# A change to a kernel

A Trainium2 kernel in raw Bass. Each change is traced through the code before it is run; then its result is given, and at the end why.

## The inputs

From the reference program:

~~~python
D_MODEL = 1024
BATCH = 1
SEQ = 512
DEPTH = 1
CTX_LEN = 256
GRID_W = 64
N_HEADS = 16
N_KV_HEADS = 4
GROUP = N_HEADS // N_KV_HEADS
HEAD_DIM = D_MODEL // N_HEADS
ATTN_WIDTH = N_HEADS * HEAD_DIM
KV_WIDTH = N_KV_HEADS * HEAD_DIM
WINDOW = 128
Q_BLOCK = 128
ROPE_BASE = 10000.0
CONV_WIDTH = D_MODEL
CONV_SIZE = 3
N_EXPERTS = 16
EXPERT_FF = D_MODEL
CAPACITY_FACTOR = 2
N_MOD = 6
IN_WIDTH = ATTN_WIDTH + 2 * KV_WIDTH + 3 * CONV_WIDTH + 2 * D_MODEL
EPS = 1e-6
NEG_INF = -1e30
GMLP_WIDTH = 768
GMLP_GROUPS = 4
GMLP_GROUP_DIM = GMLP_WIDTH // GMLP_GROUPS
GMLP_CHUNK = 128
HEAD_DIM_2 = 64
HEADS_PER_GROUP = 4
DILATED_GROUPS = ((128, 1), (512, 4), (2048, 16))
N_ATTN_GROUPS = 3
N_ATTN_HEADS = N_ATTN_GROUPS * HEADS_PER_GROUP
ATTN_WIDTH_2 = N_ATTN_HEADS * HEAD_DIM_2
ATTN_OUT_WIDTH = HEADS_PER_GROUP * HEAD_DIM_2
ATTN_BLOCK = 128
ROPE_THETA = 500000.0
ROT_DIM = HEAD_DIM_2 // 4
N_BRANCHES = 2
D_FF = 2816
CONV_WIDTH_2 = 3
_drawn_inputs = setup_inputs
def setup_inputs(seed=0):
    out = dict(first_inputs(seed))
    for name, value in second_inputs(seed + 1).items():
        if name != "x":
            out[name + "_2"] = value
    return out
def setup_inputs(seed=0):
    import zlib
    import numpy as np
    out = dict(_drawn_inputs(seed))
    spreads = {}
    factors = {'ctx': 3.696,
     'norm1_g': 5.212,
     'attn_sink': 8.0,
     'norm2_g': 6.415,
     'mix_norm_g_2': 4.801,
     'gmlp_norm_g_2': 8.0,
     'ffn_norm_g_2': 11.121,
     'conv_b_2': 31.946,
     'final_norm_g_2': 8.07}
    for name, (base, spread) in spreads.items():
        noise = np.random.default_rng([zlib.crc32(name.encode()), seed]).standard_normal(out[name].shape)
        drawn = base * np.exp(spread * noise) if base else spread * noise
        out[name] = jnp.asarray(drawn.astype(out[name].dtype))
    for name, factor in factors.items():
        out[name] = (out[name] * factor).astype(out[name].dtype)
    return out
~~~

## The kernel

This version passes the check below. Parts that the changes do not touch are left out, as marked.

~~~python
from contextlib import ExitStack
import numpy as np
import concourse.bass as bass
from concourse import mybir
P = 128
T = 512
D = 1024
L = 256
NE = 16
CAP = 64
FF = 2816
F32 = mybir.dt.float32
F32R = mybir.dt.float32r
BF16 = mybir.dt.bfloat16
I32 = mybir.dt.int32
ALU = mybir.AluOpType
ACT = mybir.ActivationFunctionType
AX = mybir.AxisListType
TWO_PI_INV = 0.15915494309189535
MAGIC = 12582912.0
C_COS, C_SIN, C_IOTA, C_FREQ, C_SIGN, C_ID = 0, 512, 1024, 1088, 1089, 1090
C_END = C_ID + 128
M_PREV, M_NEXT, M_ID = 0, 128, 256
M_END1 = 384
M2_0, M2_1, M2_2 = 0, 516, 644
M_END2 = 772
def two_pi_parts():
    parts, rest = [], 2.0 * np.pi
    for shift in (9, 21, 33):
        p = np.floor(rest * 2.0**shift) / 2.0**shift
        parts.append(float(p))
        rest -= p
    parts.append(float(np.float32(rest)))
    return parts
class Queues:
    def __init__(self, nc, ctx):
        self.nc = nc
        self.eng = {"pe": nc.tensor, "act": nc.scalar, "dve": nc.vector, "pool": nc.gpsimd, "sp": nc.sync}
        self.items = {k: [] for k in self.eng}
        self.sem = {k: ctx.enter_context(nc.semaphore(f"s_{k}")) for k in ("pe", "act", "dve", "pool")}
        self.count = {k: 0 for k in self.sem}
        self.seen = {k: {} for k in self.eng}
        self.ctx = ctx
        self.n_sems = 0
    def wait(self, e, tokens):
        for t in tokens:
            if t is None:
                continue
            if isinstance(t, list):
                self.wait(e, t)
                continue
            name, sem, value = t
            if self.seen[e].get(name, 0) >= value:
                continue
            self.seen[e][name] = value
            self.items[e].append(lambda sem=sem, value=value, e=e: self.eng[e].wait_ge(sem, value))
    def op(self, e, fn, *tokens, inc=True):
        self.wait(e, tokens)
        if inc:
            self.count[e] += 1
            sem = self.sem[e]
            self.items[e].append(lambda: fn(self.eng[e]).then_inc(sem, 1))
            return (e, sem, self.count[e])
        self.items[e].append(lambda: fn(self.eng[e]))
        return None
    def new_sem(self, name):
        return [name, self.ctx.enter_context(self.nc.semaphore(name)), 0]
    def dma(self, e, out, in_, s, *tokens):
        self.wait(e, tokens)
        s[2] += 16
        value, sem = s[2], s[1]
        self.items[e].append(lambda: self.eng[e].dma_start(out, in_).then_inc(sem, 16))
        return (s[0], sem, value)
    def load(self, out, in_, token):
        self.items["sp"].append(lambda: self.eng["sp"].dma_start(out, in_).then_inc(token[1], 16))
    def emit(self, e):
        for f in self.items[e]:
            f()
def build(nc, a, out):
    with ExitStack() as top:
        q = Queues(nc, top)
        sc = ExitStack()
        def sb(name, cols, dt=F32, stack=top, parts=P):
            return stack.enter_context(nc.sbuf_tensor(name, [parts, cols], dt))
        ps = top.enter_context(nc.psum_tensor("ps", [P, 8 * 512], F32))
        def bank(b, lo=0, hi=512):
            return ps[:, b * 512 + lo:b * 512 + hi]
        free = {b: None for b in range(8)}
        def mm(o, l, r, start, stop, *tokens, inc=False):
            return q.op("pe", lambda e: e.matmul(o, l, r, start=start, stop=stop, skip_group_check=True),
                        *tokens, inc=inc)
        def tr(o, i, ident, *tokens, inc=False):
            return q.op("pe", lambda e: e.transpose(o, i, ident), *tokens, inc=inc)
        def act(o, i, f, *tokens, bias=None, scale=None, accum=None):
            kw = {}
            if bias is not None:
                kw["bias"] = bias
            if scale is not None:
                kw["scale"] = scale
            if accum is not None:
                kw["accum_out"] = accum
            return q.op("act", lambda e: e.activation(o, i, f, **kw), *tokens)
        def tt(o, x, y, op, *tokens, e="dve"):
            return q.op(e, lambda g: g.tensor_tensor(o, x, y, op), *tokens)
        def ts(o, x, s1, s2, op0, op1, *tokens, e="dve"):
            return q.op(e, lambda g: g.tensor_scalar(o, x, s1, s2, op0, op1), *tokens)
        def ts1(o, x, s1, op0, *tokens, e="dve"):
            return q.op(e, lambda g: g.tensor_scalar(o, x, s1, None, op0), *tokens)
        def stt(o, x, s, y, op0, op1, *tokens):
            return q.op("dve", lambda g: g.scalar_tensor_tensor(o, x, s, y, op0, op1), *tokens)
        def cp(o, x, *tokens, e="dve"):
            return q.op(e, lambda g: g.tensor_copy(o, x), *tokens)
        NS = 4
# ... lines 114 to 117 left out
        class Slab:
            def __init__(self, src, nk, cols, slot, after):
                self.src, self.nk, self.cols, self.slot = src, nk, cols, slot
                self.after = after
                sem = slot[1]
                sem[2] += 16
                self.token = (sem[0], sem[1], sem[2])
                self.raw = slot[0][:, 0:nk * cols].rearrange("p (k n) -> p k n", n=cols)
                self.released = None
                self.split = None
                self.steps = prepare_steps(self)
        def slab(src, nk, cols, pool=None, after=None):
            use = pool or slots
            s = Slab(src, nk, cols, use[slab.n % len(use)], after)
            slab.n += 1
            last = slab.last.get(s.slot[1][0])
            s.prev = last
            slab.last[s.slot[1][0]] = s
            slabs.append(s)
            return s
        slab.n = 0
        slab.last = {}
        def rows(w, k0, nk, c0, nc_):
            return w[k0 * P:(k0 + nk) * P, c0:c0 + nc_].rearrange("(k p) n -> p k n", p=P)
        wsp = []
        wfree = [None, None]
        state = {"nsplit": 0}
        def prepare(s):
            for _ in s.steps:
                pass
        def prepare_steps(s):
# ... lines 149 to 153 left out
            halves = [slice(0, n // 2), slice(n // 2, n)]
            t1 = [act(hi[:, c], src[:, c], ACT.Copy, s.token, wfree[i]) for c in halves]
            for c, t in zip(halves, t1):
                yield
                t2 = tt(lo[:, c], src[:, c], hi[:, c].bitcast(F32), ALU.subtract, s.token, wfree[i], t)
            s.released = t2
            s.split = (hi[:, 0:n].rearrange("p (k n) -> p k n", n=s.cols),
# ... lines 161 to 164 left out
        def advance():
            soon[:] = [g for g in soon if next(g, soon) is not soon]
        def ahead(s):
            prepare(s)
            k = plan.index(s)
            if k + 1 < len(plan) and slabs.index(plan[k + 1]) <= slabs.index(s) + 3:
                prepare(plan[k + 1])
        lb = {"banks": [0, 1], "n": 0}
        def next_bank():
            b = lb["banks"][lb["n"] % len(lb["banks"])]
            lb["n"] += 1
            return b
        late = []
        def flush():
            run = late[:]
            late.clear()
            for f in run:
                f()
        def lin_t(*args):
            for _ in lin_steps(*args):
                pass
        def lin_wide(s, hh, hl, N, evac, *tokens):
# ... lines 187 to 201 left out
            for m in range(nm):
                free[bs[m]] = evac(m, bank(bs[m], 0, N), done[m - nm])
        def lin_steps(parts, hh, hl, N, evac, *tokens):
            nm = parts[0].cols // P
            tot = sum(s.nk for s in parts)
            bs = [None] * nm
            if len(parts) > 1:
                bs = [next_bank() for _ in range(nm)]
            base = 0
            for n, s in enumerate(parts):
                ahead(s)
                hi, lo, tok, i = s.split
# ... lines 214 to 246 left out
                    mm(o, hi[:, k, c], hh[:, k, 0:N], k == 0, False, free[b], tok, *g)
                    mm(o, hi[:, k, c], hl[:, k, 0:N], False, False)
                    t = mm(o, lo[:, k, c], hh[:, k, 0:N], False, k == s.nk - 1, inc=k == s.nk - 1)
                    if k == s.nk - 1:
                        wfree[i] = t
                        free[b] = evac(m, o, t)
                        flush()
                    if k % 2:
                        advance()
                        if near and s not in early and m == 0 and k == 1:
                            soon.append(plan[n].steps)
                        yield
        def lin_n(s, hh, hl, toks, evac, *tokens):
            ahead(s)
            hi, lo, tok, i = s.split
            for n, cols in enumerate(toks):
                b = next_bank()
                o = bank(b, 0, s.cols)
                for k in range(s.nk):
                    w = (free[b], tok) if k == 0 else ()
                    g = [t[k] if isinstance(t, dict) else t for t in tokens]
                    mm(o, hh[:, k, cols], hi[:, k, :], k == 0, False, *w, *g)
                    mm(o, hl[:, k, cols], hi[:, k, :], False, False)
                    t = mm(o, hh[:, k, cols], lo[:, k, :], False, k == s.nk - 1, inc=k == s.nk - 1)
                free[b] = evac(n, o, t)
            wfree[i] = t
        cst = sb("cst", C_END)
        vrow = sb("vrow", 128)
        acc2 = sb("acc2", 512)
        vrow2 = acc2[:, 0:128]
        vt1 = sb("vt1", 112)
        vt2 = sb("vt2", 112)
        sink = sb("sink", 16)
        ones = sb("ones", 128)
        onesrow = sb("onesrow", 512)
        epst = sb("epst", 1)
        halfpi = sb("halfpi", 1)
        cT = sb("cT", 16)
        modT = sb("modT", 96)
        gA1 = sb("gA1", 8)
        gAc = sb("gAc", 8)
        gA2 = sb("gA2", 8)
        mrow = sb("mrow", 256, parts=2)
        small = sb("small", 192)
        tb = sb("tb", 1540)
        state["tb"] = None
        X = sb("X", 4096)
        x_d = nc.dram_tensor("x_spill", (P, 4096), F32, kind="Internal").ap()
        s_sp = q.new_sem("s_sp")
        Xv = X[:, :].rearrange("p (c t) -> p c t", t=T)
        s_cst = q.new_sem("s_cst")
        s_id = q.new_sem("s_id")
        s_snk = q.new_sem("s_snk")
        s_vec = q.new_sem("s_vec")
        s_vec2 = q.new_sem("s_vec2")
        s_x = q.new_sem("s_x")
        s_ctx = q.new_sem("s_ctx")
        s_mask = q.new_sem("s_mask")
        s_out = q.new_sem("s_out")
        ident = cst[:, C_ID:C_ID + 128]
        sc1 = ExitStack()
        KR = sb("KR", 8192, F32R, sc1)
        M = sb("M", 4096, F32, sc1)
        A = sb("A", 4096, F32, sc1)
        V = sb("V", 1536, F32, sc1)
        tb2 = sb("tb2", 1024, F32, sc1)
        tbr = sb("tbr", 512, F32R, sc1)
        mk = sb("mk", M_END1, BF16, sc1)
        wsp[:] = [[sb(f"wsp{i}{h}", 2048, F32R, sc1) for h in "hl"] for i in range(2)]
        H = sb("H", 8192, F32R, sc1)
        Hh = H[:, 0:4096].rearrange("p (c t) -> p c t", t=T)
        Hl = H[:, 4096:8192].rearrange("p (c t) -> p c t", t=T)
        def vec_rows(s, dst, *vs):
            r = 0
            t = None
            for v in vs:
                n = v.shape[0]
                t = q.dma("act", dst[r:r + n, :], v, s)
                r += n
            return t
        def r128(v):
            return v.rearrange("(a p) -> a p", p=P)
        s_c = q.new_sem("s_c")
        crow = acc2[:, 128:256]
        t_cc = vec_rows(s_c, crow, r128(a["c"][0]), r128(a["c_ctx"]))
        t_id = q.dma("act", ident, a["const_a"][:, C_ID:C_ID + 128], s_id)
        t_vec = vec_rows(s_vec, vrow, r128(a["b_mod"][0]), r128(a["norm1_g"][0]),
                         r128(a["norm2_g"][0]), r128(a["final_norm_g"]),
                         a["conv_w"][0].rearrange("k (a p) -> (k a) p", p=P))
        ctok = A[:, 2048:4096].rearrange("p (a d) -> p a d", d=D)
        xtok = M[:, :].rearrange("p (a d) -> p a d", d=D)
        t_ctx = q.dma("act", ctok, a["ctx"][0].rearrange("(a p) d -> p a d", p=P), s_ctx)
        t_x = q.dma("act", xtok, a["x"][0].rearrange("(a p) d -> p a d", p=P), s_x)
        t_vec2 = vec_rows(s_vec2, vrow2, r128(a["mix_norm_g_2"][0]), r128(a["ffn_norm_g_2"][0]),
                          r128(a["final_norm_g_2"]),
                          a["conv_w_2"][0].rearrange("k (a p) -> (k a) p", p=P), r128(a["conv_b_2"][0]))
        t_cst = q.dma("act", cst[:, 0:C_ID], a["const_a"][:, 0:C_ID], s_cst)
        t_sink = q.dma("act", sink[:, :],
                       a["attn_sink"].rearrange("o g j -> o (g j)").to_broadcast([P, 16]), s_snk)
        t_mask = q.dma("pool", mk[:, :], a["const_b"], s_mask)
        t_ones = q.op("pool", lambda e: e.memset(ones[:, :], 1.0 / D))
        t_eps = q.op("pool", lambda e: e.memset(epst[:, :], 1e-6))
        t_onesrow = q.op("pool", lambda e: e.memset(onesrow[:, :], 1.0))
        t_c0 = tr(bank(1, 0, 16), crow[0:16, :], ident[0:16, 0:16], t_id, t_cc, inc=True)
        bmod = vt1[:, 0:48]
        n1g, n2g, fng = vt1[:, 48:56], vt1[:, 56:64], vt1[:, 64:72]
        cw = vt1[:, 72:96]
        cTv = cT[:, :].rearrange("p (k w) -> p k w", w=2)
        t_c = act(cTv[:, :, 0], bank(1, 0, 8), ACT.Silu, t_c0)
        t_c = free[1] = act(cTv[:, :, 1], bank(1, 8, 16), ACT.Silu, t_c0)
        t_vt = {}
        def vectors():
            t = tr(bank(0, 0, 96), vrow[0:96, :], ident[0:96, 0:96], t_vec, free[0], inc=True)
            t_vt["t"] = free[0] = cp(vt1[:, 0:96], bank(0, 0, 96), t)
        modv = modT[:, :].rearrange("p (c w) -> p c w", w=2)
        def mod_slab(s, n):
            b = next_bank()
            for k in range(8):
                t = mm(ps[0:2, b * 512:b * 512 + 256], cTv[:, k, :], s.raw[:, k, :], k == 0, k == 7,
                       *((free[b], t_c, s.token) if k == 0 else ()), inc=k == 7)
            s.released = t
            if not t_vt:
                vectors()
            t = cp(mrow[:, :], ps[0:2, b * 512:b * 512 + 256], t, state.get("mrow"))
            for h in range(2):
                t2 = tr(bank(b, 256 + 2 * h, 258 + 2 * h), mrow[:, h * P:(h + 1) * P], ident[0:2, 0:2], t,
                        inc=h == 1)
            state["mrow"] = t2
            for h in range(2):
                c = 2 * n + h
                t = ts1(modv[:, c, :], bank(b, 256 + 2 * h, 258 + 2 * h), bmod[:, c:c + 1], ALU.add, t2, t_vt["t"])
            free[b] = t
            return t
        sums = []
        def mod_late(s, n):
            i = n % 2
            o = acc2[:, i * 256:i * 256 + 256]
            t = ts1(o, s.raw[:, 0, :], cTv[:, 0, 0:1], ALU.mult, s.token, t_c, state.get(("acc2", i)))
            for k in range(1, 8):
                t = stt(o, s.raw[:, k, :], cTv[:, k, 0:1], o, ALU.mult, ALU.add, t)
                if k == 7:
                    s.released = t
                if k % 2:
                    yield
            def pe():
                for h in range(2):
                    t2 = mm(bank(5, 256 + h, 257 + h), o[:, h * P:(h + 1) * P], onesrow[:, 0:1], True, True, t,
                            free[5], t_onesrow, inc=h == 1)
                state[("acc2", i)] = t2
                state["mod"] = tt(modv[:, 2 * n:2 * n + 2, 0], bank(5, 256, 258), bmod[:, 2 * n:2 * n + 2], ALU.add,
                                  t2, free[5])
                free[5] = [state["mod"], free[5]] if free[5] else state["mod"]
            sums.append(pe)
        def to_t(src, ntile, dst, t_in):
            for c in range(8):
                b = next_bank()
                for i in range(ntile):
                    t = tr(bank(b, i * P, (i + 1) * P), src[:, i, c * P:(c + 1) * P], ident,
                           *((free[b], t_in, t_id) if i == 0 else ()), inc=i == ntile - 1)
                if c % 2:
                    t = cp(dst[:, c, :], bank(b, 0, ntile * P), t)
                else:
                    t = act(dst[:, c, :], bank(b, 0, ntile * P), ACT.Copy, t)
                t_dst[c] = free[b] = t
        class Norm:
            def __init__(self, b, acc, N=T, weights=None, bufs=None, e="dve", after=None):
                self.b, self.N, self.g, self.n, self.e = b, N, weights, 0, e
                self.acc = acc
                self.bufs = bufs or [tb[:, 0:512], tb[:, 512:1024]]
                after = after or state["tb"]
                self.tok = {0: after, 1: after}
                self.sum = after
            def add(self, c, x, *tokens):
                i = self.n % 2
                o = self.acc if self.n == 0 else self.bufs[i][:, 0:self.N]
                sc_ = None if self.g is None else self.g[:, c:c + 1]
                t = act(o, x, ACT.Square, *tokens, self.sum if self.n == 0 else self.tok[i], scale=sc_)
                self.square, self.squared = o, t
                if self.n:
                    t = self.tok[i] = tt(self.acc, self.acc, o, ALU.add, t, self.sum, e=self.e)
                self.sum = t
                self.n += 1
            def mean(self):
                self.last = mm(bank(self.b, 0, self.N), ones[:, :], self.acc, True, True, self.sum, t_ones,
                               free[self.b], inc=True)
                return self.last
            def root(self, rs, mean=True):
                if mean:
                    self.mean()
                t = act(rs, bank(self.b, 0, self.N), ACT.Sqrt, self.last, t_eps, bias=epst[:, :])
                free[self.b] = t
                self.done = q.op("dve", lambda e: e.reciprocal(rs, rs), t)
                self.rs = rs
        def apply(norm, src, gA, evac, *tokens, dst=None):
            N = norm.N
            last = {0: norm.tok[0], 1: norm.tok[1]}
            for c in range(8):
                o = dst[:, c, :] if dst is not None else tb[:, (c % 2) * 512:(c % 2) * 512 + N]
                t = stt(o, src[:, c, 0:N], gA[:, c:c + 1], norm.rs, ALU.mult, ALU.mult, norm.done, *tokens,
                        last[c % 2])
                state["apply"] = t
                last[c % 2] = evac(c, o, t)
            state["tb"] = [last[0], last[1]]
        def split_to(hh, hl, done, gB=None, after=None):
            def f(c, o, t):
                N = o.shape[-1]
                if gB is not None:
                    t = act(o, o, ACT.Identity, t, bias=gB[:, c:c + 1])
                t1 = act(hh[:, c, 0:N], o, ACT.Copy, t, after)
                t2 = tt(hl[:, c, 0:N], o, hh[:, c, 0:N].bitcast(F32), ALU.subtract, t, t1, after, e="pool")
                done[c] = t2
                return t2
            return f
        w_mod, w_in = a["w_mod"][0], a["w_in"][0]
        s_mod = [slab(rows(w_mod, 0, 8, 256 * n, 256), 8, 256) for n in range(8)]
        def sp_slab(w, k0, nk, c0, ncols=256):
            s = slab(rows(w, k0, nk, c0, ncols), nk, ncols)
            plan.append(s)
            return s
# ... lines 466 to 468 left out
        def q_slab(g, m):
            s_q[g, m] = sp_slab(w_in, 0, 8, 256 * g + P * m, P)
        def mod2_slab():
            n = 8 + len(s_mod2)
            s_mod2.append(slab(rows(w_mod, 0, 8, 256 * n, 256), 8, 256))
# ... lines 474 to 510 left out
        t_gA = stt(gAc[:, :], modv[:, 8:16, 1], 1.0, n1g, ALU.add, ALU.mult, t_mod)
        t = tr(bank(5, 0, 112), vrow2[0:112, :], ident[0:112, 0:112], t_vec2, inc=True)
        t_vt2 = cp(vt2[:, :], bank(5, 0, 112), t)
        free[5] = t_vt2
        mixg, ffng, fin2g = vt2[:, 0:8], vt2[:, 8:16], vt2[:, 16:24]
# ... lines 516 to 526 left out
        Q = KR[:, 6144:8192].rearrange("p (i t) -> p i t", t=T)
        Vx = V[:, 0:1024].rearrange("p (a n) -> p a n", n=256)
        Vc = V[:, 1024:1536].rearrange("p (a n) -> p a n", n=256)
        def twice(src, hi, lo, m, N, t):
            tr_ = tbr[:, 0:N]
            t0 = act(tr_, src, ACT.Copy, t, state.get("tbr"))
            for par in range(2):
                g = 2 * m + par
                r = slice(64 * par, 64 * par + 64)
                for half in (slice(0, 64), slice(64, 128)):
                    t1 = act(hi[half, g, :], src[r, :], ACT.Copy, t)
                    t2 = tt(lo[half, g, :], src[r, :], tr_[r, :].bitcast(F32), ALU.subtract, t0)
            state["tbr"] = t2
            return [t1, t2]
        t_kc = []
        def ev_ck(m, o, t):
            s = tb[:, 0:L]
            t = act(s, o, ACT.Copy, t, state["tb"])
            state["tb"] = twice(s, KCh, KCl, m, L, t)
            t_kc.append(state["tb"])
            return t
        lin_wide(s_ck, Hh, Hl, L, ev_ck, t_ch)
        def ev_cv(n, o, t):
            return cp(Vc[:, n, :], o, t)
        lin_n(s_cv, Hh, Hl, [slice(i * P, (i + 1) * P) for i in range(2)], ev_cv)
        t_vc = free[lb["banks"][(lb["n"] - 1) % 2]]
# ... lines 553 to 555 left out
        apply(nx, Xv, gA1, split_to(Hh, Hl, t_h, sh1, after=t_ctx_done), t_gA)
        state["tb2"] = t_nctx
        t_spill = q.dma("act", x_d, X[:, :], s_sp, state["apply"])
        cosT, sinT = cst[:, C_COS:C_COS + 512], cst[:, C_SIN:C_SIN + 512]
        half_turn = list(range(16, 32)) + list(range(16))
        def rope(o, t, cos, sin, mask, after):
            u, w = tb2[:, 0:512], tb2[:, 512:1024]
            t1 = q.op("dve", lambda e: e.stream_shuffle(w, o, mask), t, after)
            t2 = tt(u, o, cos, ALU.mult, t, t_cst, after)
            t3 = tt(w, w, sin, ALU.mult, t1, t_cst, e="pool")
            t4 = tt(u, u, w, ALU.add, t2, t3, e="pool")
            return u, t4, t2
        t_kx = []
        def ev_k(m, o, t):
            u, t4, t2 = rope(o, t, cosT, sinT, half_turn, state.get("tb2"))
            state["tb2"] = twice(u, Kh, Kl, m, T, t4)
            t_kx.append(state["tb2"])
            return t2
        lin_wide(s_k, Hh, Hl, T, ev_k, t_h)
        lin_n(s_v, Hh, Hl, [slice(i * P, (i + 1) * P) for i in range(4)], lambda n, o, t: cp(Vx[:, n, :], o, t))
        t_vx = free[lb["banks"][(lb["n"] - 1) % 2]]
        pbuf = [M[:, 0:1280].rearrange("p (i n) -> p i n", n=640), M[:, 1280:2560].rearrange("p (i n) -> p i n", n=640)]
# ... lines 578 to 587 left out
        def scores(g, b, jj, t_q):
            lo_, hi_ = max(0, b - 1) * P, min(4, b + 2) * P
            W = hi_ - lo_
# ... lines 591 to 595 left out
            for i in range(2):
# ... lines 597 to 600 left out
                else:
                    w0, c0 = 3 * 512 - W, 3 * 512
                S0, S1 = ps[:, w0:w0 + W], ps[:, c0:c0 + 256]
                qa = Q[:, idx, b * P:(b + 1) * P]
                mm(S0, qa, Kh[:, g, lo_:hi_], True, False, t_q, t_kx, free[2 + 2 * i], free[3])
                mm(S0, qa, Kl[:, g, lo_:hi_], False, False)
                if b > 0:
                    mm(ps[:, w0:w0 + P], idb, mk[:, M_PREV:M_PREV + P], False, b == 3, t_mask)
                if b < 3:
                    mm(ps[:, w0 + W - P:w0 + W], idb, mk[:, M_NEXT:M_NEXT + P], False, True, t_mask)
                mm(S1, qa, KCh[:, g, :], True, False, t_kc, free[3])
                t = mm(S1, qa, KCl[:, g, :], False, True, inc=True)
                state["scores"] = state["scores", jj] = t
                S_[i] = (h, ps[:, min(w0, c0):min(w0, c0) + W + 256])
            for i in range(2):
                h, S = S_[i]
                mx = sm[:, base + i:base + i + 1]
                t = q.op("dve", lambda e, mx=mx, S=S: e.reduce_max(mx, S, axis=AX.X), t, p_free[pn])
            for i in range(2):
                h, S = S_[i]
# ... lines 621 to 628 left out
        def normalise(job):
            g, b, jj, pn, lo_, nch, t_pn = job
            base, W, pb = 8 * pn, nch * P, pbuf[pn]
            for i in range(2):
                su, es = sm[:, 32 + base + i:33 + base + i], sm[:, 48 + base + i:49 + base + i]
                t = tt(su, su, es, ALU.add, t_pn[i])
                t = q.op("dve", lambda e, su=su: e.reciprocal(su, su), t)
                t_pn[i] = ts1(pb[:, i, 0:W + 256], pb[:, i, 0:W + 256], su, ALU.mult, t, e="dve")
# ... lines 637 to 680 left out
            def ev_u(m, o, t):
                t_u[m] = act(us[:, m, :], o, ACT.Copy, t, t_tb0, prev.get(("z", m)))
                return t_u[m]
            def ev_c(m, o, t):
                c = 2 * g + m
                y = yf[:, c, :]
                t1 = tt(z[:, 1:513], o, us[:, m, :], ALU.mult, t, t_u[m], t_z0, zst["free"])
                prev[("z", m)] = t1
                t = ts1(y, z[:, 0:512], cw[:, c:c + 1], ALU.mult, t1, t_spill)
                t = stt(y, z[:, 1:513], cw[:, 8 + c:9 + c], y, ALU.mult, ALU.add, t)
                t = stt(y, z[:, 2:514], cw[:, 16 + c:17 + c], y, ALU.mult, ALU.add, t)
                prev[("s", m)] = zst["free"] = t
                return t1
            def ev_b(m, o, t):
                c = 2 * g + m
                t_y[c] = tt(yf[:, c, :], yf[:, c, :], o, ALU.mult, t, prev[("s", m)])
                return t_y[c]
# ... lines 698 to 704 left out
        def q_units(g, m):
            def ev_q(_, o, t):
                u, t4, t2 = rope(o, t, cosT, sinT, half_turn, state.get("tb2"))
                def parts():
                    yield
                    t0 = act(tbr[:, :], u, ACT.Copy, t4, state.get("tbr"), scale=0.125)
# ... lines 711 to 726 left out
        def mods():
            for n in range(16):
                yield from mod_late(s_mod2[n], 8 + n)
        def fills():
            mod_steps, n = mods(), 0
            for g in range(4):
                for _ in between(g):
                    if n % 2 == 0:
                        next(mod_steps, None)
                    n += 1
                    yield
            for _ in mod_steps:
                pass
# ... lines 740 to 787 left out
                def ev_g(m, o, t):
                    t_g[m] = act(sg[:, m, :], o, ACT.Sigmoid, t, state.get("tb"), prev.get(("sg", m)))
                    return t_g[m]
                def ev_p(m, o, t):
                    t, prev[("sg", m)] = put(2 * n + m, o, sg[:, m, :], t, t_g[m])
                    return t
# ... lines 794 to 798 left out
        def put_first(c, o, s, t, tg):
            t_m[c] = tt(Mv[:, c, :], o, s, ALU.mult, t, tg, t_conv)
            return t_m[c], t_m[c]
# ... lines 802 to 811 left out
        def split_m(c):
            t1 = act(Hh[:, c, :], Mv[:, c, :], ACT.Copy, state["h_done"], t_m[c])
            t_mh[c] = tt(Hl[:, c, :], Mv[:, c, :], Hh[:, c, :].bitcast(F32), ALU.subtract, t1)
# ... lines 815 to 849 left out
        def put_second(c, o, s, t, tg):
            t = tt(s, o, s, ALU.mult, t, tg)
            for _ in range(4):
                next(trig_steps, None)
            t_m[c] = tt(Mv[:, c, :], Mv[:, c, :], s, ALU.add, t)
            if c > 5:
                split_m(c)
            return t, t_m[c]
        def last_gate():
            state["h_done"] = wfree[s_ga[3][0].split[3]]
            for c in range(6):
                split_m(c)
# ... lines 862 to 869 left out
        HT = sb("HT", 8192, F32R, sc2)
# ... lines 871 to 877 left out
        XE = sb("XE", 4096, F32, sc2)
        G = sb("G", 2048, F32R, sc2)
        hs = sb("hs", 1024, F32, sc2)
        hT = sb("hT", 1024, F32, sc2)
        Y = sb("Y", 2048, F32, sc2)
        gr = sb("gr", 512, F32, sc2)
        GT = sb("GT", 1024, F32, sc2)
# ... lines 885 to 896 left out
        def xslab(w, k0):
            slot, after = turns[xn["n"] % len(turns)]
            xn["n"] += 1
            return slab(rows(w, k0, 2, 0, 1024), 2, 1024, pool=[slot], after=after)
# ... lines 901 to 923 left out
        def turn_x(c):
            b = 4 + c % 2
            for i in range(4):
                t = tr(bank(b, i * P, (i + 1) * P), Xv[:, c, i * P:(i + 1) * P], ident, t_X[c], free[b], inc=i == 3)
            v = bank(b).rearrange("p (i d) -> p i d", d=P)
            hi, lo = (h[:, :, c * P:(c + 1) * P] for h in htv)
            t0 = act(hi, v, ACT.Copy, t, t_ga)
            rt["ht"] = free[b] = tt(lo, v, hi.bitcast(F32), ALU.subtract, t0, t_ga)
            rt["lg"] = mm(ps[0:16, 6 * 512:7 * 512], wrgv[:, c, :], Xv[:, c, :], c == 0, c == 7, t_wrg,
                          free[6], inc=c == 7)
        for n in range(4):
            def ev_o(m, o, t):
                c = 2 * n + m
                t_X[c] = stt(Xv[:, c, :], o, g1c[:, c:c + 1], Xv[:, c, :], ALU.mult, ALU.add, t, t_reload)
                n2.add(c, Xv[:, c, :], t_X[c])
                late.append(lambda: turn_x(c))
                return t_X[c]
# ... lines 941 to 950 left out
        free[6] = t
# ... lines 952 to 960 left out
        free[b] = t
# ... lines 962 to 975 left out
        free[6] = t
# ... lines 977 to 989 left out
        free[6] = t_slt
# ... lines 991 to 996 left out
        def onehot(o, e0, ne, *tokens):
            return tt(o, iota.unsqueeze(1).unsqueeze(1).to_broadcast([P, 4, ne, 64]),
                      slt3[:, :, e0:e0 + ne].unsqueeze(3).to_broadcast([P, 4, ne, 64]), ALU.is_equal, t_slt, *tokens)
# ... lines 1000 to 1027 left out
        def gate_rows(pr):
            g4 = gr[:, :].rearrange("p (i e j) -> p i e j", e=2, j=64)
            t0 = onehot(g4, 2 * pr, 2, gr_st["free"])
            t0 = tt(g4, g4, af3[:, :, 2 * pr:2 * pr + 2].unsqueeze(3).to_broadcast([P, 4, 2, 64]), ALU.mult, t0)
            def pe():
                for i in range(4):
                    t = tr(bank(7, i * P, (i + 1) * P), gr[:, i * P:(i + 1) * P], ident, t0, free[7], inc=i == 3)
                gr_st["free"] = t
                gated[pr] = free[7] = cp(GT[:, (pr % 2) * 512:(pr % 2) * 512 + 512], bank(7), t, last_p1,
                                         gr_st.get(pr - 2))
            return pe
# ... lines 1039 to 1065 left out
        def turn(e, t2):
            n = e % 2
            for c in range(4):
                t = tr(bank(4, c * P, (c + 1) * P), hsv[n][:, c * P:(c + 1) * P], ident, t2, free[4], inc=c == 3)
            hs_free[n] = t
            t = cp(hT[:, n * 512:(n + 1) * 512], bank(4), t, hT_free[n])
            free[4] = t
            return t
# ... lines 1074 to 1091 left out
        def combine(pr, bs=(7,), hook=None):
            for c in range(8):
                b = bs[c % len(bs)]
                t = mm(bank(b), Yv[pr % 2][:, c * P:(c + 1) * P], GT[:, (pr % 2) * 512:(pr % 2) * 512 + 512], True, True,
                       t_Y[pr], gated[pr], free[b],
                       inc=True)
                free[b] = t_X2[c] = stt(Xv[:, c, :], bank(b), g2c[:, c:c + 1], Xv[:, c, :], ALU.mult, ALU.add, t)
                flush()
                if hook:
                    hook(c)
            Y_free[pr % 2] = gr_st[pr] = t
# ... lines 1103 to 1121 left out
        H = sb("H2", 8192, F32R, sc3)
        Hh = H[:, 0:4096].rearrange("p (c t) -> p c t", t=T)
        Hl = H[:, 4096:8192].rearrange("p (c t) -> p c t", t=T)
        def sp3(w, k0, nk, c0, ncols=256):
            s = slab(rows(w, k0, nk, c0, ncols), nk, ncols, pool=slots)
            plan.append(s)
            return s
# ... lines 1129 to 1166 left out
            def weighted():
                if c:
                    wsum[:] = [stt(wacc, sq, fsq[:, c:c + 1], wacc, ALU.mult, ALU.add, t_sq, wsum[:])]
                else:
                    wsum[:] = [ts1(wacc, sq, fsq[:, c:c + 1], ALU.mult, t_sq, wsum[:])]
                wdone[c] = wsum[0]
# ... lines 1173 to 1197 left out
        apply(nf, Xv, gg, split_to(Hh, Hl, t_h, after=p2), t_gg)
        t = free[0] = act(rs1, bank(0), ACT.Sqrt, nf.last, t_eps, bias=epst[:, :])
        def first_norm():
            t_rs1 = q.op("dve", lambda e: e.reciprocal(rs1, rs1), t_s1)
            for c in range(8):
                yield
                t_N[c] = stt(Xv[:, c, :], Xv[:, c, :], fng[:, c:c + 1], rs1, ALU.mult, ALU.mult, t_app, t_Xr[c],
                             t_rs1)
# ... lines 1206 to 1235 left out
            def ev_gu(m, o, t):
                c = 2 * n + m
                t_u[c] = act(ugv[:, c, :], o, ACT.Gelu, t, p2)
                return t_u[c]
# ... lines 1240 to 1247 left out
        free[b] = t_wsT
        t_v = {}
        for n in range(3):
            def ev_gv(i, o, t):
                next(norm_steps, None)
                t_v[i] = act(vgv[:, i, 256 * n:256 * n + 256], o, ACT.Gelu, t, p2)
                return t_v[i]
# ... lines 1255 to 1292 left out
        def put_a(c, o, s, t, tg):
            t_m[c] = tt(Mv[:, c, :], o, s, ALU.mult, t, tg, p2)
            return t_m[c], t_m[c]
# ... lines 1296 to 1299 left out
        m2_d = nc.dram_tensor("m2_spill", (P, 4096), F32, kind="Internal").ap()
# ... lines 1301 to 1326 left out
        def rope2(o, t):
            w, u = tb[:, 0:512], tb[:, 512:1024]
            t1 = q.op("dve", lambda e: e.stream_shuffle(w, o, turn8), t, ropes["tb"], t_gm)
            t2 = tt(u, o, cos2, ALU.mult, t, ropes["tb"], t_cs)
            t3 = tt(w, w, sin2, ALU.mult, t1, t_sn, e="pool")
            t4 = tt(u, u, w, ALU.add, t2, t3, e="pool")
            return u, t4, t2
# ... lines 1334 to 1349 left out
        def queries(g, o, t):
            u, t4, t2 = rope2(o, t)
            def parts():
                yield
                t0 = act(tbr2[:, :], u, ACT.Copy, t4, ropes["tbr"], t_gm, scale=0.125)
# ... lines 1355 to 1366 left out
        def keys(g, o, t):
            u, t4, t2 = rope2(o, t)
            def parts():
                yield
                t0 = act(tbr2[:, :], u, ACT.Copy, t4, ropes["tbr"], t_gm)
# ... lines 1372 to 1385 left out
        def scores2(r, jj):
            for i in range(2):
# ... lines 1388 to 1393 left out
                for g in (1, 2):
                    S1 = ps[:, s1 + (g - 1) * P:s1 + g * P]
                    qa = q2v[:, g, i, r:T:4]
                    mm(S1, qa, k2hv[:, g, i, r:T:4], True, False)
                    mm(S1, qa, k2lv[:, g, i, r:T:4], False, False)
                    mo = M2_1 if g == 1 else M2_2
                    t = mm(S1, idb2[:, :], mk2[:, mo:mo + P], False, True, inc=g == 2)
            ropes["scores"] = t
            t_pn = []
            S_ = [ps[:, 1024:1792], ps[:, 1792:2560]]
            for i in range(2):
                n = 6 * (r % 2) + i
                mx = small[:, 96 + n:97 + n]
                t = q.op("dve", lambda e, mx=mx, S=S_[i]: e.reduce_max(mx, S, axis=AX.X), t)
            for i in range(2):
                n = 6 * (r % 2) + i
# ... lines 1410 to 1415 left out
        def normalise2(r, t_pn):
            for i in range(2):
                n = 6 * (r % 2) + i
                su = small[:, 100 + n:101 + n]
                t = q.op("dve", lambda e, su=su: e.reciprocal(su, su), t_pn[i])
                t_pn[i] = ts1(ppv[r % 2][:, i, :], ppv[r % 2][:, i, :], su, ALU.mult, t)
            return t_pn
        def turn2(r, t_pn):
            t_ev = []
            for c0 in (0, 2, 4):
                bk = 6 + (c0 // 2) % 2
                for c in (c0, c0 + 1):
                    for i in range(2):
                        p0 = c * P if i == 0 else (c + 2) % 6 * P
                        t = tr(bank(bk, (c - c0) * 256 + i * P, (c - c0) * 256 + (i + 1) * P),
                               ppv[r % 2][:, i, p0:p0 + P], ident, t_pn, free[bk], inc=c == c0 + 1 and i == 1)
                t2 = act(pT2[:, c0 * 256:c0 * 256 + 512], bank(bk), ACT.Copy, t, used2["pT"])
                free[bk] = t2
# ... lines 1434 to 1449 left out
        def gates1():
            for n in range(4):
                def ev(m, o, t):
                    c = 2 * n + m
                    t_sg1[c] = act(sg1[:, c, :], o, ACT.Sigmoid, t, t_xs)
                    return t_sg1[c]
                yield from lin_units(s_g1[n], Hh, Hl, T, ev)
# ... lines 1457 to 1500 left out
        Mv = M2[:, :].rearrange("p (c t) -> p c t", t=T)
        t_mr = q.dma("act", M2[:, :], m2_d, s_sp, t_ms, t_sc)
        lb["banks"] = [0, 1, 2, 3, 4, 5, 6, 7]
        MH = sb("MH", 8192, F32R, scm)
# ... lines 1505 to 1508 left out
        def put_b(c, o, t):
            s_ = sg1[:, c, :]
            t0 = tt(s_, o, s_, ALU.mult, t, t_sg1[c])
            t = tt(s_, Mv[:, c, :], s_, ALU.add, t0, t_mr)
            t1 = act(mh[:, c, :], s_, ACT.Copy, t, p3)
            t_mh[c] = tt(ml[:, c, :], s_, mh[:, c, :].bitcast(F32), ALU.subtract, t1, p3, e="pool")
            return t0
        lin_t([s_bb], ybhv, yblv, T, put_b, t_y2)
        t_reload = q.dma("act", X[:, :], x_d, s_sp, t_mh[7], t_xs)
        t_ga = t_h_done
        t_X3 = {}
# ... lines 1520 to 1522 left out
            def ev_o2(m, o, t):
                c = 2 * n + m
                t_X3[c] = tt(Xv[:, c, :], o, Xv[:, c, :], ALU.add, t, t_reload)
                n3.add(c, Xv[:, c, :], t_X3[c])
                return t_X3[c]
# ... lines 1528 to 1534 left out
        apply(n3, Xv, ffng, split_to(Hh, Hl, t_h3, after=t_ga), t_X3[7])
# ... lines 1536 to 1548 left out
        for half in range(2):
            t_hf = {}
            for n in range(6):
                def ev_a(m, o, t):
                    c = 11 * half + 2 * n + m
                    z = av[:, m, :]
                    t0 = act(z[:, 2:514], o, ACT.Copy, t, t_a0, prev.get(("cv", m)), t_wo2)
                    y = acv[:, m, :]
                    t = ts1(y, z[:, 0:512], cw2[:, c:c + 1], ALU.mult, t0, prev.get(("g", m)), t_wo2)
                    t = stt(y, z[:, 1:513], cw2[:, 22 + c:23 + c], y, ALU.mult, ALU.add, t)
                    t = stt(y, z[:, 2:514], cw2[:, 44 + c:45 + c], y, ALU.mult, ALU.add, t)
                    prev[("cv", m)] = t
                    prev[("a", m)] = act(y, y, ACT.Gelu, t, bias=cb2[:, c:c + 1])
                    return t0
                def ev_v(m, o, t):
                    c = 2 * n + m
                    y = acv[:, m, :]
                    t0 = tt(y, y, o, ALU.mult, t, prev[("a", m)])
                    t1 = act(hfhv[:, c, :], y, ACT.Copy, t0, hf_free)
                    t2 = tt(hflv[:, c, :], y, hfhv[:, c, :].bitcast(F32), ALU.subtract, t1, hf_free)
                    prev[("g", m)] = t2
                    t_hf[c] = t2
                    return t0
# ... lines 1572 to 1575 left out
                def ev_d(m, o, t):
                    c = 2 * n + m
                    t_X3[c] = tt(Xv[:, c, :], o, Xv[:, c, :], ALU.add, t, state["apply"])
                    if half:
                        n4.add(c, Xv[:, c, :], t_X3[c])
                    return t_X3[c]
# ... lines 1582 to 1587 left out
        def ev_last(c, o, t):
            t_F[c] = t
            return t_F[c]
        n4.root(tb[:, 1024:1536])
        apply(n4, Xv, fin2g, ev_last, t_X3[7], n4.sum, dst=Xv)
        tk_out = []
        for c0 in (0, 4):
            for i in range(4):
                b = next_bank()
                for c in range(c0, c0 + 4):
                    t = tr(bank(b, (c - c0) * P, (c - c0 + 1) * P), Xv[:, c, i * P:(i + 1) * P], ident, t_F[c],
                           free[b], inc=c == c0 + 3)
                o = ov[:, i, c0 * P:c0 * P + 512]
                t = cp(o, bank(b), t, hf_free) if i % 2 else act(o, bank(b), ACT.Copy, t, hf_free)
                free[b] = t
                tk_out.append((i, c0, t))
        sc3.close()
        for s in slabs:
            toks = [s.after] if s.after else []
            if s.prev is not None:
                toks.append(s.prev.released)
                assert s.prev.released is not None
            q.wait("sp", [t for t in toks if t is not None])
            dst = s.slot[0][:, 0:s.nk * s.cols].rearrange("p (k n) -> p k n", n=s.cols)
            q.load(dst, s.src, s.token)
        for i, c0, te in tk_out:
            c = slice(c0 * P, c0 * P + 512)
            t = q.dma("sp", out[0, i * P:(i + 1) * P, c], ov[:, i, c], s_out, te)
        q.wait("sp", [t])
        block = top.enter_context(nc.Block())
        @block.sync
        def _(e):
            q.emit("sp")
        @block.scalar
        def _(e):
            q.emit("act")
        @block.vector
        def _(e):
            q.emit("dve")
        @block.gpsimd
        def _(e):
            q.emit("pool")
        @block.tensor
        def _(e):
            q.emit("pe")
def constants():
    t = np.arange(T)
    f = np.float32
    inv = (f(10000.0) ** (-np.arange(16, dtype=f) / f(16))).astype(f)
    row, col = (t // 64).astype(f), (t % 64).astype(f)
    ar, ac = row[:, None] * inv[None], col[:, None] * inv[None]
    ang = np.concatenate([ar, ar, ac, ac], -1).astype(f)
    cos, sin = np.cos(ang).astype(f), np.sin(ang).astype(f)
    sign = np.where(np.arange(64) % 32 < 16, f(-1), f(1))
    a = np.zeros((P, C_END), f)
    a[:, C_COS:C_COS + 512] = np.tile(cos.T, (2, 1))
    a[:, C_SIN:C_SIN + 512] = np.tile((sin * sign).T, (2, 1))
    a[:, C_IOTA:C_IOTA + 64] = np.arange(1, 65, dtype=f)
    inv2 = (f(500000.0) ** (-np.arange(0, 16, 2, dtype=f) / f(16))).astype(f)
    for p in range(P):
        d = p % 64
        if d < 16:
            a[p, C_FREQ] = inv2[d % 8]
            a[p, C_SIGN] = -1.0 if d < 8 else 1.0
    a[:, C_ID:C_ID + 128] = np.eye(P, dtype=f)
    neg = f(-1e30)
    qi, ki = np.arange(P)[:, None], np.arange(P)[None, :]
    b = np.zeros((P, M_END1), f)
    b[:, M_PREV:M_PREV + P] = np.where(ki >= qi, f(0), neg)
    b[:, M_NEXT:M_NEXT + P] = np.where(ki <= qi, f(0), neg)
    b[:, M_ID:M_ID + P] = np.eye(P, dtype=f)
    c = np.zeros((P, M_END2), f)
    dist = 4 * np.arange(P)[:, None] - (np.arange(515) - 3)[None, :]
    c[:, M2_0:M2_0 + 515] = np.where((dist >= 0) & (dist <= 128), f(0), neg)
    c[:, M2_1:M2_1 + P] = np.where(ki <= qi, f(0), neg)
    c[:, M2_2:M2_2 + P] = np.where((ki <= qi) & (ki % 4 == qi % 4), f(0), neg)
    return {"const_a": a, "const_b": b, "const_c": c}
def kernel(**inputs):
    import concourse.bacc as _bacc
    from concourse.bass_utils import run_bass_kernel_spmd as _run
    nc = _bacc.Bacc("TRN2", target_bir_lowering=False, num_devices=1)
    arrays, aps = {}, {}
    for name, x in list(inputs.items()) + list(constants().items()):
        x = np.ascontiguousarray(x)
        arrays[f"in_{name}"] = x
        aps[name] = nc.dram_tensor(f"in_{name}", x.shape, mybir.dt.from_np(x.dtype), kind="ExternalInput").ap()
    out = nc.dram_tensor("out_0", (1, T, D), F32, kind="ExternalOutput").ap()
    build(nc, aps, out)
    r = _run(nc, [arrays], core_ids=[0])
    return r.results[0]["out_0"]
~~~

## The check

Each version is built for the chip and then run in the instruction-level simulator with its race detector on. The run must end, and the outputs must be finite and agree with the reference within bounds. A version can fail by a data race, a semaphore race, a deadlock, NaN or inf, wrong values, a read of memory that it has not written, or a refusal by the build. The simulator fills memory that was never written with NaN and refuses most reads of bytes that still belong to an earlier tile.

## Change 1, to the kernel above

~~~diff
--- before.py
+++ after.py
@@ -19,7 +19,8 @@
 TWO_PI_INV = 0.15915494309189535
 MAGIC = 12582912.0
 C_COS, C_SIN, C_IOTA, C_FREQ, C_SIGN, C_ID = 0, 512, 1024, 1088, 1089, 1090
-C_END = C_ID + 128
+C_SEL = C_ID + 128
+C_END = C_SEL + 2
 M_PREV, M_NEXT, M_ID = 0, 128, 256
 M_END1 = 384
 M2_0, M2_1, M2_2 = 0, 516, 644
@@ -286,7 +287,7 @@
         gA1 = sb("gA1", 8)
         gAc = sb("gAc", 8)
         gA2 = sb("gA2", 8)
-        mrow = sb("mrow", 256, parts=2)
+        mrow = sb("mrow", 256)
         small = sb("small", 192)
         tb = sb("tb", 1540)
         state["tb"] = None
@@ -316,20 +317,20 @@
         H = sb("H", 8192, F32R, sc1)
         Hh = H[:, 0:4096].rearrange("p (c t) -> p c t", t=T)
         Hl = H[:, 4096:8192].rearrange("p (c t) -> p c t", t=T)
-        def vec_rows(s, dst, *vs):
+        def vec_rows(s, dst, *vs, e="act"):
             r = 0
             t = None
             for v in vs:
                 n = v.shape[0]
-                t = q.dma("act", dst[r:r + n, :], v, s)
+                t = q.dma(e, dst[r:r + n, :], v, s)
                 r += n
             return t
         def r128(v):
             return v.rearrange("(a p) -> a p", p=P)
         s_c = q.new_sem("s_c")
         crow = acc2[:, 128:256]
-        t_cc = vec_rows(s_c, crow, r128(a["c"][0]), r128(a["c_ctx"]))
-        t_id = q.dma("act", ident, a["const_a"][:, C_ID:C_ID + 128], s_id)
+        t_cc = vec_rows(s_c, crow, r128(a["c"][0]), r128(a["c_ctx"]), e="sp")
+        t_id = q.dma("sp", cst[:, C_ID:C_END], a["const_a"][:, C_ID:C_END], s_id)
         t_vec = vec_rows(s_vec, vrow, r128(a["b_mod"][0]), r128(a["norm1_g"][0]),
                          r128(a["norm2_g"][0]), r128(a["final_norm_g"]),
                          a["conv_w"][0].rearrange("k (a p) -> (k a) p", p=P))
@@ -347,30 +348,35 @@
         t_ones = q.op("pool", lambda e: e.memset(ones[:, :], 1.0 / D))
         t_eps = q.op("pool", lambda e: e.memset(epst[:, :], 1e-6))
         t_onesrow = q.op("pool", lambda e: e.memset(onesrow[:, :], 1.0))
-        t_c0 = tr(bank(1, 0, 16), crow[0:16, :], ident[0:16, 0:16], t_id, t_cc, inc=True)
+        t_c0 = tr(bank(4, 0, 16), crow[0:16, :], ident[0:16, 0:16], t_id, t_cc, inc=True)
         bmod = vt1[:, 0:48]
         n1g, n2g, fng = vt1[:, 48:56], vt1[:, 56:64], vt1[:, 64:72]
         cw = vt1[:, 72:96]
         cTv = cT[:, :].rearrange("p (k w) -> p k w", w=2)
-        t_c = act(cTv[:, :, 0], bank(1, 0, 8), ACT.Silu, t_c0)
-        t_c = free[1] = act(cTv[:, :, 1], bank(1, 8, 16), ACT.Silu, t_c0)
+        t_c = act(cTv[:, :, 0], bank(4, 0, 8), ACT.Silu, t_c0)
+        t_c = free[4] = act(cTv[:, :, 1], bank(4, 8, 16), ACT.Silu, t_c0)
         t_vt = {}
+        sel2 = cst[:, C_SEL:C_SEL + 2]
+        t_zero = [q.op("dve", lambda e, b=b: e.memset(ps[0:98, b * 512:b * 512 + 256], 0.0)) for b in (1, 2, 3)]
         def vectors():
             t = tr(bank(0, 0, 96), vrow[0:96, :], ident[0:96, 0:96], t_vec, free[0], inc=True)
             t_vt["t"] = free[0] = cp(vt1[:, 0:96], bank(0, 0, 96), t)
         modv = modT[:, :].rearrange("p (c w) -> p c w", w=2)
         def mod_slab(s, n):
             b = next_bank()
-            for k in range(8):
-                t = mm(ps[0:2, b * 512:b * 512 + 256], cTv[:, k, :], s.raw[:, k, :], k == 0, k == 7,
-                       *((free[b], t_c, s.token) if k == 0 else ()), inc=k == 7)
+            for k2 in range(2):
+                for j in range(4):
+                    k = 2 * j + k2
+                    t = mm(ps[32 * j:32 * j + 2, b * 512:b * 512 + 256], cTv[:, k, :], s.raw[:, k, :], k2 == 0,
+                           k2 == 1, *((free[b], t_c, t_zero, s.token) if k2 + j == 0 else ()), inc=k2 + j == 4)
             s.released = t
             if not t_vt:
                 vectors()
-            t = cp(mrow[:, :], ps[0:2, b * 512:b * 512 + 256], t, state.get("mrow"))
+            R = 98
+            t = cp(mrow[0:R, :], ps[0:R, b * 512:b * 512 + 256], t, state.get("mrow"))
             for h in range(2):
-                t2 = tr(bank(b, 256 + 2 * h, 258 + 2 * h), mrow[:, h * P:(h + 1) * P], ident[0:2, 0:2], t,
-                        inc=h == 1)
+                t2 = mm(bank(b, 256 + 2 * h, 258 + 2 * h), mrow[0:R, h * P:(h + 1) * P], sel2[0:R, :], True, True,
+                        t, inc=h == 1)
             state["mrow"] = t2
             for h in range(2):
                 c = 2 * n + h
@@ -1650,6 +1656,8 @@
             a[p, C_FREQ] = inv2[d % 8]
             a[p, C_SIGN] = -1.0 if d < 8 else 1.0
     a[:, C_ID:C_ID + 128] = np.eye(P, dtype=f)
+    for w in range(2):
+        a[w::32, C_SEL + w] = 1.0
     neg = f(-1e30)
     qi, ki = np.arange(P)[:, None], np.arange(P)[None, :]
     b = np.zeros((P, M_END1), f)
~~~

### Trace

1. The hunks, in order.
 - Constants: `C_SEL = 1218`, `C_END = 1220`; `cst` grows by two fp32 columns.
 - `mrow` goes from 2 partitions to 128, 256 columns.
 - `vec_rows` gains `e`; the `crow` loads and the identity load move from the ACT queue to the SP queue. The identity load now covers `cst[:, 1090:1220]`. Semaphores `s_c` and `s_id`.
 - The transpose of `crow` and its two Silu reads move from bank 1 to bank 4; `free[4]` is set in place of `free[1]`.
 - New `sel2`, and new `t_zero`: three VectorE memsets of partitions 0-97, columns 0-255, in banks 1, 2, 3.
 - `mod_slab`: eight matmuls spread over four column tiles, a copy of 98 rows, and two matmuls with `sel2` in place of two transposes.
 - `constants()`: `a[w::32, C_SEL + w] = 1.0`.

2. Shape of the constant. `a = np.zeros((P, C_END), f)` is sized by `C_END`, so `const_a` has 1220 columns and the DMA slice `[1090:1220]` is 130 wide on both sides. The other load, `cst[:, 0:C_ID]`, stops at 1090. No column is loaded twice and none is missed. `ident` remains `cst[:, 1090:1218]`.

3. Space. Does the growth overflow SBUF? Persistent buffers with the new `cst` (4880) come to 4880+512+2048+448+448+64+512+2048+4+4+64+384+96+1024+768+6160+16384 = 35848 bytes per partition. The `sc1` group is 32768+16384+16384+6144+4096+2048+768+32768+32768 = 144128. The slots are declared in omitted lines; four slots of 2048 fp32 would be 32768. That totals 212744 against about 208 KiB, leaving next to nothing. Rounding to 32 bytes adds 16 for `cst`, 28 each for `epst` and `halfpi`, and 16 for `tb`: 212832, still about at that limit. With that rounding old and new `cst` both occupy 4896, so growth would be nil; without it, 8 bytes. A tensor on 2 partitions reserves its columns on all partitions anyway, so `mrow` costs nothing more. The slot size is an assumption, but it takes an 8-byte margin to fail here.

4. The moved DMAs. `q.dma("sp", ...)` appends to `items["sp"]` while the kernel is traced; slab loads are appended after `sc3.close()`. So SP issues the two `crow` loads and the identity load first, with no waits. `s_c` reaches 32 after both loads, and `t_cc` is (s_c, 32). Two DMAs share this semaphore, but the only wait is for the full sum, which no partial arrival of either can meet. `t_id` is (s_id, 16), one DMA. `crow` is `acc2[:, 128:256]` and `vrow2` is `acc2[:, 0:128]`, disjoint, so the different queues do not clash.

5. Bank 4 for the c vectors. `t_c0` writes `bank(4, 0, 16)`; ACT reads columns 0-7 and 8-15 after it. Could another PE write land in bank 4 before ACT has read it? `to_t` and `mod_slab` wait `free[b]`. The first `mod_slab` matmul also waits `t_c`, so every PE instruction queued after it is behind both reads. Only an instruction in the omitted part between, before the first `mod_slab`, that ignores `free[4]` could break this; none is printed.

6. The memsets. VectorE writes 4-byte zeros into PSUM, starting at partition 0, which is legal. They have no waits. The printed code has no earlier VectorE operation, so the tokens are dve 1, 2, 3. PE handles banks 4 and 0 nearby (`vectors` uses bank 0). Moving the c transpose away from bank 1 is what keeps the bank-1 memset from colliding with it. `wait` recurses into the list `t_zero`, and every slab's first matmul carries it.

7. Which banks does `mod_slab` get? `lb` starts as [0, 1], while the memsets cover 1, 2, 3. The call is in omitted lines. A test from the old code: with bank 0 for slab 0, `vectors()` would transpose 96 rows into `bank(0, 0, 96)` before the copy to `mrow` is issued, and would overwrite columns 0-95 of the sums. The old version passes, so slab 0 is not in bank 0; a list starting from 1 is consistent. If a later slab took an unzeroed bank, the copy to `mrow` could read rows 2-31 that nothing has written. The printed lines do not show that list.

8. The eight matmuls by hand. Trip 1: k2=0, j=0, k=0, rows 0-1, start, with waits. Then j=1: k=2, rows 32-33, start. j=2: k=4, rows 64-65. j=3: k=6, rows 96-97. Next k2=1: k=1, 3, 5, 7 with stop. All k from 0 to 7 appear once. `k2 + j == 4` holds only at k2=1, j=3, since k2=0 reaches at most 3. So the last matmul alone increments; TensorE matmuls complete in program order, so this token covers all eight.

9. Do four open groups in one bank destroy one another? The Trainium skill's PSUM page says a `first_mm` clears the bank's bits only over the 32-partition quadrants its output touches, and that groups in different quadrants are independent. Rows 0, 32, 64, 96 lie in four quadrants. Each accumulating matmul finds its own bits set. Simultaneous writes by different column tiles into one bank are allowed; all four use the full 128 rows, hence no differing row tiles. Start partition 96 is among the legal column positions 0/32/64/96. M=2 and N=256 fit.

10. The copy of 98 rows. Rows 2-31, 34-63 and 66-95 hold the memset's zeros until another instruction such as `to_t` writes them: a start matmul clears bits, not data, and M=2 leaves inactive rows untouched. The copy waits for PE, and PE waited for the memsets, so this read is ordered. `mrow[0:98]` is fully written before being read. Should `to_t` use the bank between slabs, those rows would hold finite values, and zero in `sel2` removes them.

11. The `sel2` product. Output is M=128 by N=2, K=98. `sel2` column 0 has ones in rows 0, 32, 64, 96; column 1 in rows 1, 33, 65, 97 (row 97 is the last included). The result is `sum_j mrow[32j+w, hP+p]` at [p, w], exactly the old transposed layout. Columns 256-259 do not overlap 0-255. The second `start` clears bits for the whole bank, yet the first product's data remains. `sel2` is loaded under `t_id`, which PE waited for before `t_c0`.

12. Reuse. The next writer of `mrow` waits `state["mrow"] = t2`; the next matmul in the bank waits `free[b]`, the last `ts1`. The product matmuls wait the copy, so PE does not write the bank while VectorE reads it. No cyclic wait appears.

13. Could PE touch banks 1-3 while a memset runs? `to_t` waits `free[b]`, `t_in` and `t_id`; `free[b]` no longer includes anything for bank 1, and none of the three includes `t_zero`. If the omitted part called `to_t` in those banks before the first `mod_slab`, nothing would order it. After the first `mod_slab`, PE's wait on dve 3 covers all. The call order is unseen, so this remains a residual risk and not a finding.

14. Weighing. Every printed new access has an ordering wait, and the arithmetic regroups one fp32 sum. The riskiest new access is the 98-row read of PSUM, closed by the `t_zero` memsets with `sel2` zeros. Residual risk: the unseen bank list and call order (data race, or a read of memory that it has not written). The forecast is that the version passes.

Verdict before the run: it passes the check (chance of passing: 80 in 100).

### Result

The version passed the check.

## Why change 1 passed

A near version failed with a data race:

~~~text
PsumBankConflict: PSUM bank conflict (core 0): PE WRITE(ps) and the earlier DVE WRITE(ps) both use PSUM bank 1, partitions 0-31, and nothing orders them: the earlier instruction is DVE instruction #1 and engine PE is only synchronized with DVE instructions through #0.
Prior Instruction I-2624 : DVE Memset out=[dt.float32@ps_set+512:[[4096, 98], [1, 256]]] mode=Const constant=0  update:S[s_dve]++1
[cut]
~~~

From that version to this one:

~~~diff
--- before.py
+++ after.py
@@ -349,11 +349,11 @@
         t_eps = q.op("pool", lambda e: e.memset(epst[:, :], 1e-6))
         t_onesrow = q.op("pool", lambda e: e.memset(onesrow[:, :], 1.0))
-        t_c0 = tr(bank(1, 0, 16), crow[0:16, :], ident[0:16, 0:16], t_id, t_cc, inc=True)
+        t_c0 = tr(bank(4, 0, 16), crow[0:16, :], ident[0:16, 0:16], t_id, t_cc, inc=True)
         bmod = vt1[:, 0:48]
         n1g, n2g, fng = vt1[:, 48:56], vt1[:, 56:64], vt1[:, 64:72]
         cw = vt1[:, 72:96]
         cTv = cT[:, :].rearrange("p (k w) -> p k w", w=2)
-        t_c = act(cTv[:, :, 0], bank(1, 0, 8), ACT.Silu, t_c0)
-        t_c = free[1] = act(cTv[:, :, 1], bank(1, 8, 16), ACT.Silu, t_c0)
+        t_c = act(cTv[:, :, 0], bank(4, 0, 8), ACT.Silu, t_c0)
+        t_c = free[4] = act(cTv[:, :, 1], bank(4, 8, 16), ACT.Silu, t_c0)
         t_vt = {}
         sel2 = cst[:, C_SEL:C_SEL + 2]
~~~

The risky access is the new `t_zero`: three VectorE memsets of banks 1, 2 and 3 that wait for nothing. Any TensorE write to those banks must therefore be ordered after them. In the printed code the first `mod_slab` matmul supplies that order, because its tokens include `t_zero`. PE follows its queue in order, so later PE writes are behind it too.

The `crow` transpose comes earlier and waits only for `t_id` and `t_cc`. It is safe because it writes `bank(4, 0, 16)`, which no memset touches, and `free[4]` then carries the last Silu read.

The near version kept `bank(1, 0, 16)`. Its message blames a DVE memset at `ps_set+512`, the start of bank 1, against a PE write there on partitions 0-31, with PE synchronized with DVE only through #0. The PE instruction is not printed, but it must be this transpose: it is the only PE write that the differing lines move, and with it in bank 4 the conflict is gone.

The rule comes from the message and the Trainium skill's PSUM page: two engines in one bank and quadrant need an order, and the page counts disjoint columns as a collision too. How the near version behaves on a chip is not run.

The trace in hindsight. The forecast was right. Step 6 decided it: it states that the memsets have no waits and that moving the transpose off bank 1 keeps them apart, which the near version's message bears out. One sentence of step 14 is too broad: it says that every printed new access has an ordering wait, while the memsets, as step 6 says, wait for nothing, and their order comes from PE waiting for `t_zero`. The counts hold: 35848 + 144128 + 32768 = 212744 bytes, and 212832 with the rounding of step 3, against about 208 KiB.

Step 3 assumed the slot size. Steps 5, 7 and 13 rested on left-out lines for the bank list and call order. The pass shows that this order raised no race and no NaN in the simulator, and that the build found space; it does not confirm the slot size or the bank list.

To carry over. When a memset of PSUM is added with no wait on it or earlier in its engine's queue, list every instruction of another engine that touches those banks and check that each is ordered after the memset (for example by its own wait for the memset's token, or behind an instruction that waited for it) or uses a different bank or quadrant, including early ones at other columns.
